# A change to a kernel

A Trainium2 kernel in raw Bass. Each change is traced through the code before it is run; then its result is given, and at the end why.

## The inputs

From the reference program:

~~~python
D_MODEL = 1024
BATCH = 1
SEQ = 1024
DEPTH = 1
DEC_BATCH = 8
DEC_SEQ = 8
PAST_LEN = 8192
PAGE_SIZE = 128
RW_HEAD = 64
RW_HEADS = D_MODEL // 128
RW_DIM = RW_HEADS * RW_HEAD
RW_DECAY_LORA = 64
RW_A_LORA = 64
RW_GATE_LORA = 128
RW_LN_EPS = 64e-5
RW_COLS = 3 * RW_DIM + RW_DECAY_LORA + RW_A_LORA + RW_GATE_LORA
SSM_DIM = D_MODEL
SSM_HEAD = 64
SSM_HEADS = SSM_DIM // SSM_HEAD
SSM_GROUPS = 2
SSM_STATE = 128
SSM_CONV = 4
SSM_CHUNK = 128
SSM_CONV_DIM = SSM_DIM + 2 * SSM_GROUPS * SSM_STATE
SSM_COLS = SSM_DIM + SSM_CONV_DIM + SSM_HEADS
GATE_COLS = 2 * D_MODEL
IN_COLS = RW_COLS + SSM_COLS + GATE_COLS
PEER_HEADS = 8
PEER_NKEYS = 128
PEER_EXPERTS = PEER_NKEYS * PEER_NKEYS
PEER_TOPK = 16
PEER_DKEY = 256
PEER_BLOCK = 128
NORM_EPS = 1e-6
kernel_name = 'rwkv7_mamba2_peer_hybrid_step'
~~~

The reference program's inputs, by name, type and shape:

~~~text
x_prompt: float32 [1, 1024, 1024]
x_sample: float32 [8, 8, 1024]
c_prompt: float32 [1, 1024]
c_sample: float32 [8, 1024]
state_shift: float32 [1, 8, 1024]
state_wkv: float32 [1, 8, 8, 64, 64]
state_conv: float32 [1, 8, 3, 1536]
state_ssm: float32 [1, 8, 16, 64, 128]
w_ada: float32 [1, 1024, 6144]
b_ada: float32 [1, 6144]
norm1_g: float32 [1, 1024]
w_in: float32 [1, 1024, 6416]
rw_mu: float32 [1, 1792]
rw_w0: float32 [1, 512]
rw_w2: float32 [1, 64, 512]
rw_a0: float32 [1, 512]
rw_a2: float32 [1, 64, 512]
rw_g2: float32 [1, 128, 512]
rw_k_k: float32 [1, 512]
rw_k_a: float32 [1, 512]
rw_r_k: float32 [1, 8, 64]
rw_ln_w: float32 [1, 512]
rw_ln_b: float32 [1, 512]
ssm_conv_w: float32 [1, 4, 1536]
ssm_conv_b: float32 [1, 1536]
ssm_dt_bias: float32 [1, 16]
ssm_A_log: float32 [1, 16]
ssm_D: float32 [1, 16]
ssm_norm_w: float32 [1, 1024]
w_pa: float32 [1, 512, 1024]
w_pb: float32 [1, 1024, 1024]
w_out: float32 [1, 1024, 1024]
norm2_g: float32 [1, 1024]
peer_wq: float32 [1, 1024, 2048]
peer_keys: float32 [1, 8, 2, 128, 128]
peer_u: float32 [1, 16384, 1024]
peer_v: float32 [1, 16384, 1024]
final_g: float32 [1024]
w_ada_f: float32 [1024, 2048]
b_ada_f: float32 [2048]
~~~

## The kernel

This version passes the check below. Parts that the changes do not touch are left out, as marked.

~~~python
from contextlib import ExitStack
import numpy as np
import concourse.bass as bass
from concourse import mybir
F32 = mybir.dt.float32
F32R = mybir.dt.float32r
I32 = mybir.dt.int32
U32 = mybir.dt.uint32
ALU = mybir.AluOpType
ACT = mybir.ActivationFunctionType
AX = mybir.AxisListType
P = 128
D = 1024
KC = D // P
SEQ = 1024
NSEQ, DSEQ = 8, 8
T = SEQ + NSEQ * DSEQ
TX = 1 + SEQ + NSEQ * (DSEQ + 1)
TXE = TX + TX % 2
NCOND = 1 + NSEQ
RH, RD = 8, 64
RDIM = RH * RD
NPAIR = RDIM // P
SH, SD, SG, SN = 16, 64, 2, 128
# ... lines 25 to 27 left out
RW_TILES = 14
PROJ_TILES = 50
XBC_TILES = 12
XBC0, RW0, Z0, GATE0, DT0 = 0, 12, 26, 34, 50
CL = 64
# ... lines 33 to 36 left out
PH, NK, TOPK = 8, 128, 16
# ... lines 38 to 53 left out
COPY_STRAIGHT, COPY_LOOP, COPY_CHUNK = 1, 2, 3
# ... lines 55 to 59 left out
        self.sem, self.steps, self.n, self.lead = sem, list(steps), len(steps), lead
# ... lines 61 to 70 left out
    def now(self, step, r):
        return r * self.n + (self.n * self.lead + self.steps.index(step) + 1)
# ... lines 73 to 82 left out
def banked(ps):
    return flat(ps[:, :, :])[:, BANKED_AT:BANKED_AT + T]
class Core:
    def __init__(self, nc, ctx, io):
        self.nc, self.ctx, self.io, self.sems, self.old = nc, ctx, io, [], []
    def sem(self, name):
        self.sems.append(self.nc.alloc_semaphore(name=name))
        return self.sems[-1]
    def retire(self, *living):
        self.old += [s_ for s_ in self.sems if s_ not in living]
        self.sems = list(living)
# ... lines 94 to 96 left out
    def twin(self, name, shape, at=None):
        if at is None:
            at = self.nc.sbuf_base - 4 * int(np.prod(shape[1:]))
        return self.nc.alloc_sbuf_tensor_at(name, shape, dtype=F32R, offset=at)
    def lasting(self, name, shape, dt=F32):
        return self.ctx.enter_context(self.nc.sbuf_tensor(name, shape, dt))
ADA_FIRST = 16
ADA_STEP = (64 - ADA_FIRST) // NCH
def scale_gain(k, at, g):
# ... lines 106 to 114 stand in the diff
        ce = sb("ce", [P, KC, NCOND])
        w = [sb(f"ada_w{i}", [P, KC, 512]) for i in range(2)]
# ... lines 117 to 128 stand in the diff
        s_par = k.sem("params_loaded")
        s_w = [k.sem(f"ada_w{i}_loaded") for i in range(2)]
        s_x = [k.sem(f"x{i}_loaded") for i in range(4)]
# ... lines 132 to 135 left out
        s_mm = k.sem("ada_matmul_done")
        s_mod = k.sem("ada_mod_done")
        s_row = k.sem("ada_row_copied")
        s_turn = k.sem("ada_row_turned")
# ... lines 140 to 146 left out
        s_last = k.sem("shift_out_gathered")
        k.s_shift_out = k.sem("shift_out_stored")
        N1 = Progress(k.sem("norm1_scaled"), "prompt", "samples")
        MO = Progress(k.sem("norm1_modulated"), "prompt", "samples_scaled", "samples")
        s_h, s_l = k.sem("xe_high_made"), k.sem("xe_low_made")
        G = ADA_FIRST // 4
        with nc.Block() as block:
            @block.sync
            def _(sp):
                def weights(g):
                    if g >= 2:
                        sp.wait_ge(s_mm, g - 1)
                    sp.dma_start(w[g % 2][:, :, :], io["w_ada"][g]).then_inc(s_w[g % 2], 16)
# ... lines 160 to 171 stand in the diff
            def _(act):
                act.wait_ge(s_c, 16)
                nc.scalar.activation(ce[:, :, :], cT[:, :, :], ACT.Exp, scale=-1.0).then_inc(s_exp, 1)
                def row_copy(g):
                    act.wait_ge(s_mm, g + 1)
                    if g >= 2:
                        act.wait_ge(s_turn, g - 1)
                    nc.scalar.activation(row[g % 2][:, :], ps[g % 2][0:NCOND, :], ACT.Copy).then_inc(s_row, 1)
                act.wait_ge(s_xs, 16)
                for kc in range(KC):
                    act.wait_ge(s_x[kc // 2], 16)
# ... lines 183 to 185 left out
                    nc.scalar.activation(sq[:, kc % 2, SEQ:T], xs[:, kc, :], ACT.Square).then_inc(s_sq, 1)
# ... lines 187 to 189 left out
                nc.scalar.activation(rstd[:, :], psn[:, 0:T], ACT.Ln, scale=1.0 / D, bias=k.const[:, 0:1]).then_inc(s_r, 1)
# ... lines 191 to 193 left out
                    row_copy(g)
                act.wait_ge(s_pad, KC + 2)
# ... lines 196 to 201 stand in the diff
                nc.gpsimd.memset(k.ones[:, :], 1.0).then_inc(s_const, 1)
                nc.gpsimd.memset(k.pairones[:, :], 0.0).then_inc(s_const, 1)
# ... lines 204 to 214 left out
                nc.gpsimd.memset(xe[:, :, 0:1], 0.0).then_inc(s_pad, 1)
                nc.gpsimd.memset(xe[:, :, TX:TXE], 0.0).then_inc(s_pad, 1)
                make_masks(k, pool, s_mask)
# ... lines 218 to 226 stand in the diff
                    pe.wait_ge(s_w[g % 2], 16 * (g // 2 + 1))
                    if g >= 2:
                        pe.wait_ge(s_row, g - 1)
                    for kc in range(KC):
                        mm = nc.tensor.matmul(ps[g % 2][0:NCOND, :], cT[:, kc, :], w[g % 2][:, kc, :],
                                              start=kc == 0, stop=kc == KC - 1)
                    mm.then_inc(s_mm, 1)
                def turn(g):
                    pe.wait_ge(s_row, g + 1)
                    if g >= 2:
                        pe.wait_ge(s_mod, g - 1)
                    for m in range(4):
                        mm = nc.tensor.matmul(pst[g % 2][:, m * NCOND:(m + 1) * NCOND], row[g % 2][:, m * P:(m + 1) * P],
                                              k.ident[0:NCOND, 0:NCOND], start=True, stop=True)
                    mm.then_inc(s_turn, 1)
# ... lines 242 to 245 left out
                turn(0)
                pe.wait_ge(s_add, KC - 1)
                for a, b in TOK_CHUNKS_BANKED:
                    mm = nc.tensor.matmul(psn[:, a:b], k.ones[:, :], total[:, a:b], start=True, stop=True)
                mm.then_inc(s_sum, 1)
                for g in range(2, G):
# ... lines 252 to 257 stand in the diff
                dve.wait_ge(s_exp, 1)
                v.tensor_scalar(ce[:, :, :], ce[:, :, :], 1.0, None, ALU.add).then_inc(s_silu, 1)
# ... lines 260 to 263 left out
                for kc in range(1, KC):
# ... lines 265 to 267 left out
                    v.tensor_tensor(total[:, :], sq[:, 0, :] if kc == 1 else total[:, :], sq[:, kc % 2, :], ALU.add).then_inc(s_add, 1)
# ... lines 269 to 321 left out
LOOP_A = 6
A_TILES = XBC_TILES + RW_TILES
# ... lines 324 to 337 left out
class Projection:
    def __init__(self, k, ctx, xh, xl):
        nc = k.nc
        self.k, self.xh, self.xl = k, xh, xl
        sb = lambda n, s, dt=F32: ctx.enter_context(nc.sbuf_tensor(n, s, dt))
        self.w = [sb(f"in_w{i}", [P, KC, P]) for i in range(2)]
        self.wh, self.wl = ([sb(f"in_w_{n}{i}", [P, KC, P], F32R) for i in range(2)] for n in ("high", "low"))
        self.wdt = sb("in_wdt", [P, KC, SH])
        self.wdth, self.wdtl = (sb(f"in_wdt_{n}", [P, KC, SH], F32R) for n in ("high", "low"))
        self.out = [sb(f"in_out{i}", [P, TX]) for i in range(2)]
        self.ps = ctx.enter_context(nc.psum_tensor("in_ps", [P, 5, 512], F32))
        self.s_w = [k.sem(f"in_w{i}_loaded") for i in range(2)]
        self.s_wdt = k.sem("in_wdt_loaded")
        self.s_high = k.sem("in_w_high_made")
        self.s_low = k.sem("in_w_low_made")
        self.s_mm = k.sem("in_tile_multiplied")
        self.s_ev = k.sem("in_tile_evacuated")
# ... lines 355 to 382 stand in the diff
        self.products(self.wh[parity], self.wl[parity], P, parity, (0, 1))
        pe.wait_ge(self.s_ev, t + 2)
        self.products(self.wh[parity], self.wl[parity], P, parity, (2,)).then_inc(self.s_mm, 1)
    def out_of_psum(self, cols, parity):
        ac = self.k.nc.scalar
        n = EXT_CHUNKS[1][1]
        big = flat(self.ps[0:cols, 2 * parity:2 * parity + 2, :])[:, 0:n]
        ac.activation(self.out[parity][0:cols, 0:n], big, ACT.Copy)
        rest = self.ps[0:cols, 4, 256 * parity:256 * parity + TX - n]
        return ac.activation(self.out[parity][0:cols, n:TX], rest, ACT.Copy)
    def evac(self, act, t, parity, earlier):
        act.wait_ge(self.s_mm, t + 1)
        if not isinstance(earlier, int) or earlier:
            act.wait_ge(self.s_st[parity], 16 * earlier)
        self.out_of_psum(P, parity).then_inc(self.s_ev, 1)
# ... lines 398 to 403 stand in the diff
            pool.wait_ge(self.s_w[parity], 16 * earlier + 16)
            pool.wait_ge(self.s_high, one)
            pool.reg_alu(one, one, 1, ALU.max)
            self.split(pool, self.w[parity], self.wh[parity], self.wl[parity], t + 1)
        def store(t, parity):
            pool.wait_ge(self.s_ev, t + 3)
# ... lines 410 to 417 stand in the diff
            for parity in range(2):
                t = 2 * r + parity
                pool.wait_ge(self.s_mm, t + 1)
                split(t + 2, parity, r + 1)
                store(t, parity)
        for t in (PROJ_TILES - 2, PROJ_TILES - 1):
            store(t, t % 2)
        for t in (PROJ_TILES - 2, PROJ_TILES - 1):
# ... lines 426 to 435 stand in the diff
        SIZE = 3 * TX + 13 * T
        arena = ctx.enter_context(nc.sbuf_tensor("pre_arena", [P, SIZE], F32))
# ... lines 438 to 440 left out
        new = c_.take(P, NXBC, NCOND, PADP)
        hp, neg_a = c_.take(SH, 2), c_.take(SH, 1)
        dx = c_.take(SH, TX)
        dkeep, dtx, ex, sq, poly = (c_.take(SH, T) for n in range(5))
# ... lines 445 to 458 left out
        s_dt = k.sem("dt_loaded")
# ... lines 460 to 466 left out
        s_rows_copied = k.sem("in_v_rows_copied")
# ... lines 468 to 470 left out
        s_lx = k.sem("rwp_lora_loaded")
        s_x = k.sem("rwp_x_loaded")
        s_w = k.sem("rwp_weights_loaded")
        s_st = k.sem("rwp_stored")
        s_rkeep = k.sem("rwp_keep_step")
        s_lora = k.sem("rwp_lora_step")
        PE = Progress(k.sem("rwp_pe"), "gate", "zw", "za", "norm", "bonus")
        AC = Progress(k.sem("rwp_act"), "gate", "sw", "a", "lam", "linv", "lprev", "ln", "rn")
        DV = Progress(k.sem("rwp_dve"), "sub", "mix", "kkr", "sq", "cs", "csx", "norm_floor", "am", "kp", "kk",
# ... lines 480 to 485 stand in the diff
                def conv_load(m):
                    pj.stored(sp, XBC0 + m)
                    if m >= 2:
                        sp.wait_ge(CD.sem, CD.now("silu", m - 2))
                        sp.wait_ge(CA.sem, CA.now("new", m - 2))
# ... lines 491 to 499 stand in the diff
                sp.dma_start(state, io["convT"]).then_inc(s_state, 16)
# ... lines 501 to 521 stand in the diff
                sp.dma_start(k.first_chunk, io["rwc"][0]).then_inc(k.s_first_chunk, 16)
# ... lines 523 to 529 stand in the diff
                g.memset(keep[:, :], 1.0).then_inc(s_rkeep, 1)
                pool.wait_ge(s_keep, 1)
                g.memset(dkeep[:, 0:SEQ].rearrange("p (c t) -> p c t", t=SL)[:, :, 0:1], 0.0).then_inc(s_keep, 1)
                g.memset(dkeep[:, SEQ:T].rearrange("p (c t) -> p c t", t=DSEQ)[:, :, 0:1], 0.0).then_inc(s_keep, 1)
                pool.wait_ge(s_rkeep, 1)
                g.memset(keep[:, 0:SEQ].rearrange("p (c t) -> p c t", t=CL)[:, :, 0:1], 0.0).then_inc(s_rkeep, 1)
                g.memset(keep[:, SEQ:T].rearrange("p (c t) -> p c t", t=DSEQ)[:, :, 0:1], 0.0).then_inc(s_rkeep, 1)
                pj.pool_side(pool)
                k.clear_retired()
# ... lines 539 to 545 stand in the diff
                        pj.tile(pe, LOOP_A * r + j, j % 2)
                for t in range(LOOP_A * A_ROUNDS, A_TILES):
                    pj.tile(pe, t, t % 2)
# ... lines 549 to 552 left out
                for r in range(B_ROUNDS):
# ... lines 554 to 567 left out
                            pe.wait_ge(DV.sem, DV.now("sq", r))
# ... lines 569 to 572 left out
                    for j in range(LOOP_A):
                        pj.tile(pe, LOOP_A * r + (A_TILES + j), j % 2)
                        pair_product(r, j)
            @block.scalar
            def _(act):
# ... lines 578 to 594 left out
                with act.Fori(0, NXBC // 2) as r:
                    for h in range(2):
# ... lines 597 to 611 left out
                        act.dma_start(io["xbc"][m][:, SEQ:T].rearrange("p (s t) -> p s t", s=NSEQ),
                                      conv_sample_view(sg[h])[:, :, 0:DSEQ]).then_inc(s_out[h], 16)
                act.wait_ge(s_rows, 2)
                act.dma_start(io["ssd_rows"], rows).then_inc(s_fin, 16)
                act.wait_ge(CA.sem, CA.now("new", NXBC - 1))
                act.dma_start(io["conv_out"], new).then_inc(s_fin, 16)
# ... lines 618 to 639 stand in the diff
                    load(r)
                    def evac(j):
                        pj.evac(act, LOOP_A * r + (A_TILES + j), j % 2, (LOOP_A // 2) * r + (A_TILES + j) // 2)
                    evac(0)
                    act.wait_ge(PE.sem, PE.now("gate", r))
                    ac.activation(gate, pa[:, 0:T], ACT.Copy).then_inc(*AC.inc("gate"))
                    evac(1)
                    act.wait_ge(s_w, 32)
                    act.wait_ge(PE.sem, PE.now("zw", r))
                    act.wait_ge(DV.sem, DV.now("mix", r))
# ... lines 650 to 659 left out
                    act.wait_ge(DV.sem, DV.now("norm_floor", r))
                    ac.activation(rn, rn, ACT.Ln).then_inc(*AC.inc("ln"))
# ... lines 662 to 678 stand in the diff
                v = nc.vector
                n = [0]
# ... lines 681 to 684 left out
                dve.wait_ge(s_dt, 32)
# ... lines 686 to 743 left out
                    v.tensor_tensor(rn, kk, kk, ALU.mult).then_inc(*DV.inc("sq"))
# ... lines 745 to 771 left out
                    v.tensor_tensor(o[3], kp, linv, ALU.mult).then_inc(*DV.inc("outs"))
# ... lines 773 to 819 left out
def in_turn(parts):
    parts = list(parts)
    while parts:
        parts = [p_ for p_ in parts if next(p_, "end") != "end"]
# ... lines 824 to 827 left out
    def __init__(self, k, ctx, tag, h, other=None):
        sb = lambda n, s: ctx.enter_context(k.nc.sbuf_tensor(f"{tag}_{n}{h}", s, F32))
# ... lines 830 to 836 left out
    nc, PE, AC, DV, h = k.nc, b.PE, b.AC, b.DV, ch.h
    ps = b.ps
# ... lines 839 to 878 left out
    nc, PE, AC, h = k.nc, b.PE, b.AC, ch.h
# ... lines 880 to 889 left out
    v, PE, DV, h = k.nc.vector, b.PE, b.DV, ch.h
# ... lines 891 to 916 left out
class RwBuffers:
    def __init__(self, k, ctx, tag, levels, chunks, after_pe, after_act, after_dve, sets=1):
        sb = lambda n, s: ctx.enter_context(k.nc.sbuf_tensor(f"{tag}_{n}", s, F32))
# ... lines 920 to 923 left out
        self.ps = ctx.enter_context(k.nc.psum_tensor(f"{tag}_ps", [P, 8, 512], F32))
        each = lambda steps: [f"{s}_{h}" for h in chunks for s in steps]
        self.PE = Progress(k.sem(f"{tag}_pe"), *in_turn_steps(chunks, ["mt", "m", "tok"], [["mx"], ["xmx"]], levels), *each(after_pe))
        self.AC = Progress(k.sem(f"{tag}_act"), *in_turn_steps(chunks, ["tok"], [["mx"]], levels), *each(after_act))
        self.DV = Progress(k.sem(f"{tag}_dve"), *in_turn_steps(chunks, ["mt", "t0", "xy0"], [["t", "xy"]], levels), *each(after_dve))
class RwSampleInput:
    def __init__(self, k, ctx):
        right = lambda n, s: ctx.enter_context(k.nc.sbuf_tensor(f"rws_{n}", s, F32, side="right"))
        self.k, self.in5, self.S = k, right("in", [P, 5, NPAIR, CL]), right("state", [P, NSEQ, NPAIR, CL])
        self.s_in = k.sem("rws_loaded")
    def load(self, eng):
        io = self.k.io
        eng.dma_start(self.in5[:, :, :, :], io["rwc"][NCH]).then_inc(self.s_in, 16)
        eng.dma_start(self.S[:, :, :, :], io["wkvT"].rearrange("s p a v -> p s a v")).then_inc(self.s_in, 16)
class SsdInput:
    def __init__(self, k, ctx, d, csb0):
        right = lambda n, s: ctx.enter_context(k.nc.sbuf_tensor(f"sp_{n}", s, F32, side="right"))
# ... lines 941 to 944 left out
        self.s_x = [k.sem(f"sp_in{i}_loaded") for i in range(3)]
# ... lines 946 to 958 left out
def phase_rw_prompt(k, rws, ssd):
    nc, io = k.nc, k.io
    BANK_Y, BANK_S, BANK_MOD = 0, 1, 2
    with ExitStack() as ctx:
        b = RwBuffers(k, ctx, "rwc", LEVELS, (0, 1), [], [], [], sets=2)
        PE, AC, DV = b.PE, b.AC, b.DV
# ... lines 965 to 968 left out
        sb = lambda n, s: ctx.enter_context(nc.sbuf_tensor(f"rwc_{n}", s, F32))
        in5 = [k.first_chunk] + [sb(f"in{i}", [P, 5, NPAIR, CL]) for i in range(1, 4)]
        S = sb("state", [P, NPAIR, CL])
        y = [sb(f"y{i}", [P, NPAIR, CL]) for i in range(2)]
        wa, wal = zip(*[(sb(f"ada{i}", [P, KC, ADA_STEP * P]), k.twin(f"rwc_ada_low{i}", [P, KC, ADA_STEP * P])) for i in range(2)])
        wah = [ctx.enter_context(nc.sbuf_tensor(f"rwc_ada_high{i}", [P, KC, ADA_STEP * P], F32R)) for i in range(2)]
# ... lines 975 to 981 left out
        s_rows_copied = k.sem("rwc_v_rows_copied")
        s_init = k.sem("rwc_state_zeroed")
        s_cond = k.sem("rwc_cond_split")
        s_ah = k.sem("rwc_ada_high_made")
        s_al = k.sem("rwc_ada_low_made")
# ... lines 987 to 998 left out
        with nc.Block() as block:
            @block.sync
            def _(sp):
# ... lines 1002 to 1037 left out
                sp.wait_ge(s_rows_copied, 16 * COPY_CHUNK * NCH)
            @block.gpsimd
            def _(pool):
                g = nc.gpsimd
                g.tensor_copy(cond[:, :, 0:NCOND], k.cT[:, :, :]).then_inc(s_cond, 1)
                g.tensor_tensor(fold[:, :], k.ident[0:2 * NCOND, 0:NCOND], k.ident[0:2 * NCOND, NCOND:2 * NCOND], ALU.add).then_inc(s_cond, 1)
                pool.wait_ge(s_cond, 2)
# ... lines 1045 to 1053 stand in the diff
            def _(pe):
                def state_part(r):
                    at = at_of(pe, r)
                    for h, ch in enumerate(b.sets[r % 2]):
                        x = in5[(2 * r + h) % 4]
                        rest = (nc.tensor.matmul(rowp, cond[:, kc, :], part[:, kc, :], start=kc == 0 and part is wah[h],
                                                 stop=kc == KC - 1 and part is wal[h])
                                for kc in range(KC) for part in (wah[h], wal[h]))
# ... lines 1062 to 1074 left out
                        at(DS, f"rhs_{h}")
                        for p_, rows in heads:
# ... lines 1077 to 1083 stand in the diff
                        else:
                            since(pe, DS, "mod_1", r - 1)
# ... lines 1086 to 1195 left out
def phase_rw_samples(k, rws):
    nc, io = k.nc, k.io
    levels = DSEQ.bit_length() - 1
    with ExitStack() as ctx:
# ... lines 1200 to 1202 left out
        PE, AC, DV = b.PE, b.AC, b.DV
        sb = lambda n, s: ctx.enter_context(nc.sbuf_tensor(f"rws_{n}", s, F32))
        in5, S, s_in = rws.in5, rws.S, rws.s_in
# ... lines 1206 to 1214 left out
        with nc.Block() as block:
# ... lines 1216 to 1265 left out
            def _(dve):
# ... lines 1267 to 1270 left out
                src = in5[:, 0:2, :, :].rearrange("p q a t -> p (q a) t").unsqueeze(2)
# ... lines 1272 to 1291 left out
def phase_ssd_prompt(k, ssd, smp, ob, d, z):
    nc, io = k.nc, k.io
    with ExitStack() as ctx:
        sb = lambda n, s: ctx.enter_context(nc.sbuf_tensor(f"sp_{n}", s, F32))
        two = lambda n, s: [sb(f"{n}{i}", s) for i in range(2)]
        inx, rows, csb, s_x, s_in = ssd.inx, ssd.rows, ssd.csb, ssd.s_x, ssd.s_in
# ... lines 1298 to 1305 left out
        S = sb("state", [P, SH, SD])
        ps = ctx.enter_context(nc.psum_tensor("sp_ps", [P, 8, 512], F32))
# ... lines 1308 to 1456 left out
    def load(self, eng):
        io = self.k.io
        eng.dma_start(self.inx[:, :, :], io["xbc"][:, :, SEQ:T].rearrange("a p t -> p a t")).then_inc(self.s_in, 16)
        eng.dma_start(self.rows[:, :, :], io["ssd_rows"][:, :, SEQ:T]).then_inc(self.s_in, 16)
        one_row = io["ssd_rows"][:, 1:2, SEQ:T].rearrange("h o t -> o h t")
        eng.dma_start(self.csb[:, :, :], bc(one_row, [P, SH, NSEQ * DSEQ])).then_inc(self.s_in, 16)
# ... lines 1463 to 1465 left out
        self.wa, self.wal = k.lasting("mg_wa0", [P, NPAIR, P]), k.twin("mg_wa0_rounded", [P, NPAIR, P])
        self.wb, self.wbl = k.lasting("mg_wb0", [P, KC, P]), k.twin("mg_wb0_rounded", [P, KC, P])
        self.s_w = k.sem("mg_w0_loaded")
    def load(self, eng, m, wa, wb, sem):
        eng.dma_start(wa[:, :, :], self.k.io["w_pa"][m]).then_inc(sem, 16)
        eng.dma_start(wb[:, :, :], self.k.io["w_pb"][m]).then_inc(sem, 16)
# ... lines 1472 to 1477 left out
def phase_ssd_samples_and_post(k, smp, oa, ob, d, z, mw):
    nc, io = k.nc, k.io
    L = NSEQ * DSEQ
    GT = KC // SG
    with ExitStack() as ctx:
        sb = lambda n, s: ctx.enter_context(nc.sbuf_tensor(f"ss_{n}", s, F32))
        inx, rows, csb = smp.inx, smp.rows, smp.csb
        y, gate, bonus = ([sb(f"{n}{i}", [P, T]) for i in range(2)] for n in ("y", "gate", "bonus"))
        S = sb("state", [P, NSEQ, SH, SD])
# ... lines 1487 to 1492 left out
        sq, rs = [arena[:, i * T:(i + 1) * T] for i in range(2)], arena[:, 2 * T:3 * T]
# ... lines 1494 to 1498 left out
        ps = ctx.enter_context(nc.psum_tensor("ss_ps", [P, 2, 512], F32))
# ... lines 1500 to 1515 left out
        PE = Progress(k.sem("ss_pe"), "col", "bc", "x", "y")
        AC = Progress(k.sem("ss_act"), "excs", "col", "btok", "dec")
        DV = Progress(k.sem("ss_dve"), "cb", "x", "diff", "end", "ce", "xd", "w", "skip")
# ... lines 1519 to 1565 left out
                    pe.wait_ge(RA.sem, RA.done("sq", p_))
                    product(ps_rw, k.pairones[:, :], rw_rs, True, True).then_inc(*RP.inc("var"))
                def total(i):
                    pe.wait_ge(SQ.sem, SQ.done("sq", i))
# ... lines 1570 to 1803 left out
    nc, io = k.nc, k.io
# ... lines 1805 to 1807 left out
        sb = lambda n, s, dt=F32: ctx.enter_context(nc.sbuf_tensor(f"mg_{n}", s, dt))
# ... lines 1809 to 1811 left out
        wa, wal = zip((mw.wa, mw.wal), both("wa1", [P, NPAIR, P]))
        wb, wbl = zip((mw.wb, mw.wbl), both("wb1", [P, KC, P]))
        wah = [sb(f"wa_high{i}", [P, NPAIR, P], F32R) for i in range(2)]
# ... lines 1815 to 1821 left out
        sq, total, tmp = [oa[:, i, :] for i in range(2)], oa[:, 2, :], oa[:, 3, :]
        ps = [ctx.enter_context(nc.psum_tensor(f"mg_ps{i}", [P, 3, 512], F32)) for i in range(2)]
        pf = [banked(p_) for p_ in ps]
        s_w = [mw.s_w, k.sem("mg_w1_loaded")]
# ... lines 1826 to 1833 left out
        s_x = [k.sem(f"mg_x{i}_loaded") for i in range(2)]
# ... lines 1835 to 1840 left out
        PE = Progress(k.sem("mg_pe"), "a", "b")
        AC = Progress(k.sem("mg_act"), "ga", "gb")
        DV = Progress(k.sem("mg_dve"), "a", "b", "sum")
# ... lines 1844 to 2041 left out
    nc, io = k.nc, k.io
    NQ = 2 * PH
    with ExitStack() as ctx:
        sb = lambda n, s: ctx.enter_context(nc.sbuf_tensor(f"sc_{n}", s, F32))
        w, wh, wl = early.u, early.uh, early.ul
# ... lines 2047 to 2054 left out
        s_w = [k.sem(f"sc_w{i}_loaded") for i in range(2)]
# ... lines 2056 to 2066 left out
        parts = (("gathered", xg, slice(0, TG), slice(0, TG)), ("dense", xd, slice(0, DP), slice(TG, SEQ)),
                 ("samples", xd, slice(DP, TD), slice(SEQ, T)))
        DV = Progress(k.sem("sc_dve"), "max1", "idx1", "rep1", "max2", "idx2")
# ... lines 2070 to 2132 left out
                def split(i):
                    act.wait_ge(s_w[i % 2], 16 * (i // 2 + 1))
                    if i >= 2:
                        act.wait_ge(s_q, i - 1)
                    nc.scalar.activation(wh[i % 2][:, :, :], w[i % 2][:, :, :], ACT.Copy).then_inc(s_wh, 1)
# ... lines 2138 to 2172 left out
                def split(i):
                    dve.wait_ge(s_wh, i + 1)
                    v.tensor_tensor(wl[i % 2][:, :, :], w[i % 2][:, :, :], wh[i % 2][:, :, :].bitcast(F32), ALU.subtract).then_inc(s_wl, 1)
# ... lines 2176 to 2241 left out
    for n, (w, half, kc) in enumerate(passes):
# ... lines 2243 to 2248 left out
        self.s_st = [k.sem(f"eg_act{i}_stored") for i in range(2)]
# ... lines 2250 to 2254 left out
        sb = lambda n, dt=F32: ctx.enter_context(self.k.nc.sbuf_tensor(f"eg_{n}", [P, KC, P], dt))
# ... lines 2256 to 2260 left out
        sb = lambda n, s, dt=F32: ctx.enter_context(self.k.nc.sbuf_tensor(f"eg_{n}", s, dt))
# ... lines 2262 to 2270 left out
    def banks(self, ctx, tag, count=RING):
        ps = [ctx.enter_context(self.k.nc.psum_tensor(f"{tag}_psa{i}", [P, 512], F32)) for i in range(count)]
        self.ps = [ps[i % count] for i in range(self.RING)]
    def exists(self, g):
        return not isinstance(g, int) or g < self.count + 2
    def load(self, sp, g, par):
        if isinstance(g, int):
            g %= self.count
        sp.dma_start(self.u[par % 2][:, :, :], self.k.io["u"][g]).then_inc(self.s_u[par % 2], 16)
# ... lines 2280 to 2312 left out
    def products(self, pe, g, par):
        pe.wait_ge(self.UL.sem, self.UL.now("all", g))
        pe.wait_ge(self.GE.sem, self.GE.earlier("all", self.RING, g))
        for mm in group_products(self.k.nc, self.ps[par], self.uh[par], self.ul[par], self.x, 0, TG):
            last = mm
            yield
        last.then_inc(*self.PU.inc("all"))
# ... lines 2320 to 2334 left out
        sb = lambda n, s, dt=F32: ctx.enter_context(nc.sbuf_tensor(f"tk_{n}", s, dt))
# ... lines 2336 to 2348 left out
        ps = [ctx.enter_context(nc.psum_tensor(f"tk_ps{i}", [P, 512], F32)) for i in range(2)]
# ... lines 2350 to 2352 left out
        PE = Progress(k.sem("tk_pe"), "turned")
# ... lines 2354 to 2510 left out
def phase_spread(k, early, selT):
    nc, io = k.nc, k.io
# ... lines 2513 to 2519 left out
    with ExitStack() as ctx:
        sb = lambda n, s, dt=F32: ctx.enter_context(nc.sbuf_tensor(f"wt_{n}", s, dt))
# ... lines 2522 to 2526 left out
        ps = ctx.enter_context(nc.psum_tensor("wt_ps", [P, BANKS, BATCH, NK], F32))
# ... lines 2528 to 2531 left out
        s_st = [k.sem(f"wt_stored{i}") for i in range(2)]
# ... lines 2533 to 2535 left out
        PE = Progress(k.sem("wt_matmul"), *batches)
# ... lines 2537 to 2645 left out
def phase_experts(k, first, x, where, gates, acc, acc_tok):
    nc, io = k.nc, k.io
    with ExitStack() as ctx:
        sb = lambda n, s, dt=F32: ctx.enter_context(nc.sbuf_tensor(f"ex_{n}", s, dt))
# ... lines 2650 to 2669 left out
        outs = [f"d{n}" for n in range(KC)]
# ... lines 2671 to 2694 left out
        with nc.Block() as block:
            @block.sync
            def _(sp):
                def load(r, more=True):
                    for s in range(2):
                        if not more:
                            sp.sem_inc(s_u[s], 16)
                            continue
                        sp.wait_ge(UL.sem, UL.now(f"u{s}", r - 1))
                        sp.dma_start(u[s][:, :, :], io["u"][2 * r + s]).then_inc(s_u[s], 16)
                    for s in range(2):
                        if more:
                            sp.wait_ge(VL.sem, VL.now(f"v{s}", r - 1))
                        sp.dma_start(vt[s][:, :], io["v"][2 * r + s]).then_inc(s_v[s], 16)
                    for s in range(2):
                        if more:
                            sp.wait_ge(MU.sem, MU.now(f"w{s}", r - 1))
                        grp = 2 * r + s
                        sl = slice(grp, grp + 1) if isinstance(grp, int) else bass.ds(grp, 1)
                        sp.dma_start(g[s][:, :, :], io["weights"][:, :, sl, :].rearrange("b p e t -> p b (e t)")).then_inc(s_g[s], 16)
# ... lines 2715 to 2718 left out
            def _(pool):
# ... lines 2720 to 2723 left out
                def turn(r, par):
                    pool.wait_ge(s_zero, one)
                    pool.reg_alu(one, one, 1, ALU.max)
                    pool.wait_ge(SX.sem, SX.earlier(f"x{NSLOT - 1}", 2, r))
                    nc.gpsimd.tensor_copy(here[par][:, :, :], where[:, :, bass.ds(SLOTS * r, SLOTS)]).then_inc(s_here, 1)
                    pool.wait_ge(s_here, r + 1)
                    pool.reg_alu(one, one, 1, ALU.max)
                    for i in range(NSLOT):
                        j, t = divmod(i, GTILES)
                        pool.wait_ge(SX.sem, SX.before(f"x{i}", r))
                        pool.reg_alu(one, one, 1, ALU.max)
                        pool.indirect_dma_start(rows[i][:, :], None, table, index(here[par][:, t, j:j + 1]),
                                                element_offset=ROW_RUNS[t][0]).then_inc(s_row[i], 16)
# ... lines 2737 to 2807 left out
            def _(dve):
                v = nc.vector
                subtract = lambda out, in0, in1: v.tensor_tensor(out, in0, in1, ALU.subtract)
# ... lines 2811 to 2898 left out
def phase_final(k, acc, acc_tok):
    nc, io = k.nc, k.io
    with ExitStack() as ctx:
        sb = lambda n, s: ctx.enter_context(nc.sbuf_tensor(f"fin_{n}", s, F32))
        x, y, tmp = sb("x", [P, KC, T]), sb("y", [P, KC, T]), sb("tmp", [P, NSEQ * DSEQ])
        sq, rstd = sb("sq", [P, 2, T]), sb("rstd", [P, T])
        turned = [ctx.enter_context(nc.psum_tensor(f"fin_turn{i}", [P, TG], F32)) for i in range(2)]
        pf = banked(ctx.enter_context(nc.psum_tensor("fin_ps", [P, 3, 512], F32)))
        s_x = [k.sem(f"fin_x1_{m}_loaded") for m in range(KC)]
# ... lines 2908 to 2915 left out
        s_st = k.sem("fin_stored")
        smp = lambda ap: ap.rearrange("p (s t) -> p s t", s=NSEQ)
        with nc.Block() as block:
# ... lines 2919 to 2928 left out
            def _(pe):
                def turn(m):
                    if m >= 2:
                        pe.wait_ge(s_res, 4 * (m - 1))
                    for t in range(GTILES):
                        mm = nc.tensor.transpose(turned[m % 2][:, t * P:(t + 1) * P], acc_tok[:, t, m * P:(m + 1) * P], k.ident[:, :])
                    mm.then_inc(s_turn, 1)
# ... lines 2936 to 2991 left out
def program(nc, io):
    with ExitStack() as ctx:
# ... lines 2994 to 3007 left out
        with ExitStack() as until_merge:
# ... lines 3009 to 3019 left out
            k.shift_out = k.lasting("shift_out", [P, KC, NCOND])
            first_ctx = ExitStack()
# ... lines 3022 to 3031 stand in the diff
            k.s_z = [k.sem(f"ssd_z{i}_loaded") for i in range(2)]
            k.s_rw_in = [k.sem(f"ro_in{i}_loaded") for i in range(2)]
            ssd_ctx = ExitStack()
            ssd = SsdInput(k, ssd_ctx, d, csb0)
            with ExitStack() as rws_ctx:
# ... lines 3037 to 3042 left out
            with nc.sbuf_tensor("ssd_z", [P, KC, T], F32) as z:
# ... lines 3044 to 3049 left out
            rstd = until_scores.enter_context(nc.sbuf_tensor("norm2_rstd", [P, T], F32, side="right"))
            with nc.sbuf_tensor("mg_oa_high", [P, NPAIR, T], F32, side="right") as xa:
# ... lines 3052 to 3054 left out
        with ExitStack() as mixer:
# ... lines 3056 to 3061 left out
            with nc.sbuf_tensor("x_gathered_high", [P, KC, TG], F32R) as xgh, \
                    nc.sbuf_tensor("x_gathered_low", [P, KC, TG], F32R) as xgl:
                xg = [xgh, xgl]
                with nc.sbuf_tensor("selT", [P, 3, TD], F32) as selT:
                    early.buffers(early_ctx, xg)
                    with nc.sbuf_tensor("val", [P, NTILE, 2 * PH, TOPK], F32) as val, \
                            nc.sbuf_tensor("idx", [P, NTILE, 2 * PH, TOPK], U32) as idx:
# ... lines 3069 to 3085 left out
def _arrays(x):
# ... lines 3087 to 3092 left out
    wa = np.concatenate([f("w_ada")[0], f("w_ada_f")], axis=1)
# ... lines 3094 to 3156 left out
~~~

## The check

Each version is built for the chip and then run in the instruction-level simulator with its race detector on. The run must end, and the outputs must be finite and agree with the reference within bounds. A version can fail by a data race, a semaphore race, a deadlock, NaN or inf, wrong values, a read of memory that it has not written, or a refusal by the build. The simulator fills memory that was never written with NaN and refuses most reads of bytes that still belong to an earlier tile.

## Change 1, to the kernel above

~~~diff
--- before.py
+++ after.py
@@ -106,9 +106,10 @@
     return k.nc.vector.scalar_tensor_tensor(out=k.mod[:, at:at + 8, :], in0=k.mod[:, at:at + 8, :], scalar=1.0,
                                             in1=bc(k.par[:, PCOLS[g]].unsqueeze(2), [P, 8, NCOND]),
                                             op0=ALU.add, op1=ALU.mult)
-def phase_start(k, xh, xl):
+def phase_start(k, pj, low_at):
     nc, io = k.nc, k.io
     NSMP = NSEQ * DSEQ
+    xh, xl = pj.xh, pj.xl
     with ExitStack() as ctx:
         sb = lambda n, s, dt=F32: ctx.enter_context(nc.sbuf_tensor(n, s, dt))
         cT = k.cT
@@ -117,12 +118,13 @@
         row = [sb(f"ada_row{i}", [NCOND, 512]) for i in range(2)]
         xe = sb("xe", [P, KC, TXE])
         xs = sb("x_samples", [P, KC, NSMP])
-        sq = sb("norm1_sq", [P, 2, T])
-        total = sb("norm1_sq_sum", [P, T])
+        sq = nc.alloc_sbuf_tensor_at("norm1_sq", [P, 2, T], dtype=F32, offset=low_at)
+        total = nc.alloc_sbuf_tensor_at("norm1_sq_sum", [P, T], dtype=F32, offset=low_at + 8 * T)
         rstd = sb("norm1_rstd", [P, T])
         ps = [ctx.enter_context(nc.psum_tensor(f"ada_ps{i}", [P, 512], F32)) for i in range(2)]
-        pst = [ctx.enter_context(nc.psum_tensor(f"ada_pst{i}", [P, 512], F32)) for i in range(2)]
-        psn = banked(ctx.enter_context(nc.psum_tensor("norm1_ps", [P, 3, 512], F32)))
+        pst_both = ctx.enter_context(nc.psum_tensor("ada_pst", [P, 2, 256], F32))
+        pst = [pst_both[:, i, :] for i in range(2)]
+        psn = banked(pj.ps[:, 0:3, :])
         smp = lambda kc: xe[:, kc, 1 + SEQ:TX].rearrange("p (s t) -> p s t", s=NSEQ)
         smp_in = lambda kc: xs[:, kc, :].rearrange("p (s t) -> p s t", s=NSEQ)
         s_c = k.sem("cond_loaded")
@@ -160,12 +162,14 @@
                 sp.dma_start(cT[:, :, :], io["cT"]).then_inc(s_c, 16)
                 sp.dma_start(k.par[:, :], io["params"]).then_inc(s_par, 16)
                 weights(0)
+                sp.dma_start(pj.wdt[:, :, :], io["w_dt"]).then_inc(pj.s_wdt, 16)
                 sp.dma_start(xs[:, :, :], io["xT"][:, :, SEQ:T]).then_inc(s_xs, 16)
                 for i in range(4):
                     sp.dma_start(xe[:, 2 * i:2 * i + 2, 1:1 + SEQ], io["xT"][:, 2 * i:2 * i + 2, 0:SEQ]).then_inc(s_x[i], 16)
                 sp.dma_start(k.shift_sb[:, :, :], io["shiftT"]).then_inc(s_sh, 16)
                 for g in range(1, G):
                     weights(g)
+                pj.load(sp, 0, 0)
                 sp.wait_ge(s_last, 2)
                 sp.dma_start(io["shift_out"], k.shift_out[:, :, :]).then_inc(k.s_shift_out, 16)
             @block.scalar
@@ -196,6 +200,8 @@
                 for kc in range(KC):
                     act.wait_ge(MO.sem, MO.done("samples", kc))
                     nc.scalar.activation(xh[:, kc, :], xe[:, kc, :], ACT.Copy).then_inc(s_h, 1)
+                nc.scalar.activation(k.shift_out[:, :, 0:1], xe[:, :, SEQ:SEQ + 1], ACT.Copy).then_inc(s_last, 1)
+                nc.scalar.activation(k.shift_out[:, :, 1:NCOND], xe[:, :, 1 + SEQ + DSEQ:TX:DSEQ + 1], ACT.Copy).then_inc(s_last, 1)
             @block.gpsimd
             def _(pool):
                 nc.gpsimd.memset(k.ident[:, :], 0.0).then_inc(s_const, 1)
@@ -218,9 +224,9 @@
                 pool.wait_ge(s_sh, 16)
                 for kc in range(KC):
                     nc.gpsimd.tensor_copy(smp(kc)[:, :, 0], k.shift_sb[:, kc, :]).then_inc(s_pad, 1)
+                pj.first_split(pool)
                 pool.wait_ge(MO.sem, MO.done("samples", KC - 1))
-                nc.gpsimd.tensor_copy(k.shift_out[:, :, 0:1], xe[:, :, SEQ:SEQ + 1]).then_inc(s_last, 1)
-                nc.gpsimd.tensor_copy(k.shift_out[:, :, 1:NCOND], xe[:, :, 1 + SEQ + DSEQ:TX:DSEQ + 1]).then_inc(s_last, 1)
+                pj.second_split(pool)
             @block.tensor
             def _(pe):
                 def group(g):
@@ -252,6 +258,7 @@
                     group(g)
                     turn(g - 1)
                 turn(G - 1)
+                pj.dt_product(pe, lambda kc: pe.wait_ge(s_l, kc + 1))
             @block.vector
             def _(dve):
                 v = nc.vector
@@ -355,28 +362,33 @@
         self.s_st = [k.sem(f"in_stored{i}") for i in range(2)]
         self.s_dt = k.sem("in_dt_step")
         self.s_dtst = k.sem("in_dt_stored")
+        self.sems = [*self.s_w, self.s_wdt, self.s_high, self.s_low, self.s_mm, self.s_ev, *self.s_st, self.s_dt, self.s_dtst]
     def stored(self, eng, t):
         eng.wait_ge(self.s_st[t % 2], 16 * (t // 2 + 1))
     def load(self, sp, t, slot):
+        if isinstance(t, int) and RW0 <= t < A_TILES:
+            t = RW0 + (t - RW0 - 2) % RW_TILES
         sp.dma_start(self.w[slot][:, :, :], self.k.io["w_in"][t]).then_inc(self.s_w[slot], 16)
     def split(self, pool, raw, high, low, count):
         g = self.k.nc.gpsimd
         g.tensor_copy(high[:, :, :], raw[:, :, :]).then_inc(self.s_high, 1)
         pool.wait_ge(self.s_high, count + 1)
         g.tensor_tensor(low[:, :, :], raw[:, :, :], high[:, :, :].bitcast(F32), ALU.subtract).then_inc(self.s_low, 1)
-    def products(self, wh, wl, cols, parity, parts):
+    def products(self, wh, wl, cols, parity, parts, ready=None):
         def at(part):
             a, b = EXT_CHUNKS[part]
             return self.ps[0:cols, 4, 256 * parity:256 * parity + b - a] if part == 2 else self.ps[0:cols, 2 * parity + part, 0:b - a]
         passes = [(w, x, kc) for kc in range(KC) for w, x in ((wh, self.xh), (wh, self.xl), (wl, self.xh))]
         for n, (w, x, kc) in enumerate(passes):
+            if ready and n % 3 == 0:
+                ready(kc)
             for part in parts:
                 a, b = EXT_CHUNKS[part]
                 mm = self.k.nc.tensor.matmul(at(part), w[:, kc, :], x[:, kc, a:b], start=n == 0, stop=n == len(passes) - 1)
         return mm
-    def dt_product(self, pe):
+    def dt_product(self, pe, ready):
         pe.wait_ge(self.s_low, 1)
-        self.products(self.wdth, self.wdtl, SH, 1, (0, 1, 2)).then_inc(self.s_dt, 1)
+        self.products(self.wdth, self.wdtl, SH, 1, (0, 1, 2), ready).then_inc(self.s_dt, 1)
     def tile(self, pe, t, parity):
         pe.wait_ge(self.s_low, t + 2)
         pe.wait_ge(self.s_ev, t + 1)
@@ -398,6 +410,9 @@
     def first_split(self, pool):
         pool.wait_ge(self.s_wdt, 16)
         self.split(pool, self.wdt, self.wdth, self.wdtl, 0)
+    def second_split(self, pool):
+        pool.wait_ge(self.s_w[0], 16)
+        self.split(pool, self.w[0], self.wh[0], self.wl[0], 1)
     def pool_side(self, pool):
         io = self.k.io
         def split(t, parity, earlier):
@@ -410,8 +425,7 @@
             pool.dma_start(io["proj"][t], self.out[parity][:, :]).then_inc(self.s_st[parity], 16)
         one = pool.alloc_register("in_one")
         pool.reg_mov(one, 1)
-        for t in range(2):
-            split(t, t, 0)
+        split(1, 1, 0)
         pool.wait_ge(self.s_dt, 2)
         pool.dma_start(io["proj"][DT0, 0:SH, :], self.out[1][0:SH, :]).then_inc(self.s_dtst, 16)
         with pool.Fori(0, PROJ_TILES // 2 - 1) as r:
@@ -426,10 +440,9 @@
             self.stored(pool, t)
 def copy_rows(k, eng, g, sem):
     eng.dma_start(k.io["expert_rows"][g][:, ROW_V:ROW_V + D], k.io["v"][g]).then_inc(sem, 16)
-def phase_inputs(k, xh, xl):
+def phase_inputs(k, pj):
     nc, io = k.nc, k.io
     with ExitStack() as ctx:
-        pj = Projection(k, ctx, xh, xl)
         keep = ctx.enter_context(nc.sbuf_tensor("pre_keep", [P, T], F32))
         rp = ctx.enter_context(nc.sbuf_tensor("rwp_rp", [P, NPAIR * 8], F32))
         lw = ctx.enter_context(nc.sbuf_tensor("rwp_lw", [P, NPAIR, 2, P], F32))
@@ -480,6 +493,9 @@
                       "b", "rk", "ends", "outs", "bonus")
         NST = 7
         c = EXP_NEG_HALF
+        def store_chunks(eng, r, n, src):
+            eng.dma_start(io["rwc"][:, :, n, r, :].rearrange("c p t -> p c t"),
+                          src.rearrange("p (c t) -> p c t", t=CL)).then_inc(s_st, 16)
         with nc.Block() as block:
             @block.sync
             def _(sp):
@@ -491,9 +507,7 @@
                     sp.dma_start(e[m % 2][:, PADP:PADP + SEQ], io["proj"][XBC0 + m, :, 1:1 + SEQ]).then_inc(s_in[m % 2], 16)
                     src = io["proj"][XBC0 + m, :, 1 + SEQ:TX].rearrange("p (s t) -> p s t", s=NSEQ)
                     sp.dma_start(conv_sample_view(e[m % 2])[:, :, PADP:], src[:, :, 1:1 + DSEQ]).then_inc(s_in[m % 2], 16)
-                sp.dma_start(pj.wdt[:, :, :], io["w_dt"]).then_inc(pj.s_wdt, 16)
-                for t in range(2):
-                    pj.load(sp, t, t)
+                pj.load(sp, 1, 1)
                 sp.dma_start(hp, io["head_params"]).then_inc(s_dt, 16)
                 sp.dma_start(rp[:, :].rearrange("p (a n) -> p a n", n=8), io["rw_params"].rearrange("a p n -> p a n")).then_inc(s_w, 16)
                 sp.dma_start(lw[:, :, :, :], io["lora_w"].rearrange("a p q m -> p a q m")).then_inc(s_w, 16)
@@ -501,21 +515,28 @@
                 sp.wait_ge(pj.s_dtst, 16)
                 sp.dma_start(dx, io["proj"][DT0, 0:SH, :]).then_inc(s_dt, 16)
                 LAG = 3
-                STRAIGHT = XBC_TILES + LAG + 1
+                STRAIGHT = A_TILES - 2
+                COPY_LATE = XBC_TILES + LAG + 1
                 for t in range(STRAIGHT):
                     sp.wait_ge(pj.s_low, t + 2)
                     pj.load(sp, t + 2, t % 2)
                     if LAG <= t < XBC_TILES + LAG:
                         conv_load(t - LAG)
-                    copy_rows(k, sp, t, s_rows_copied)
-                assert k.copied == STRAIGHT * COPY_STRAIGHT + (PROJ_TILES - 2 - STRAIGHT) * COPY_LOOP
+                    for i in range(COPY_STRAIGHT if t < COPY_LATE else COPY_LOOP):
+                        copy_rows(k, sp, t + max(0, t - COPY_LATE) + i, s_rows_copied)
+                assert k.copied == COPY_LATE * COPY_STRAIGHT + (PROJ_TILES - 2 - COPY_LATE) * COPY_LOOP
                 with sp.Fori(0, (PROJ_TILES - 2 - STRAIGHT) // 2) as r:
                     for j in range(2):
                         t = 2 * r + (STRAIGHT + j)
                         sp.wait_ge(pj.s_low, t + 2)
                         pj.load(sp, t + 2, j)
                         for i in range(COPY_LOOP):
-                            copy_rows(k, sp, 2 * COPY_LOOP * r + (STRAIGHT + COPY_LOOP * j + i), s_rows_copied)
+                            copy_rows(k, sp, 2 * COPY_LOOP * r + (2 * STRAIGHT - COPY_LATE + COPY_LOOP * j + i), s_rows_copied)
+                sp.wait_ge(DV.sem, DV.now("mix", NPAIR - 1))
+                store_chunks(sp, NPAIR - 1, 4, q[:, 2, :])
+                sp.wait_ge(DV.sem, DV.now("outs", NPAIR - 1))
+                for n in range(2):
+                    store_chunks(sp, NPAIR - 1, n, o[n])
                 sp.wait_ge(s_rows_copied, 16 * k.copied)
                 sp.wait_ge(k.s_shift_out, 16)
                 sp.wait_ge(s_st, 16 * NST * NPAIR + 16 * NST)
@@ -523,7 +544,6 @@
             @block.gpsimd
             def _(pool):
                 g = nc.gpsimd
-                pj.first_split(pool)
                 g.memset(dkeep, 1.0).then_inc(s_keep, 1)
                 for i in range(2):
                     g.memset(e[i][:, 0:PADP], 0.0).then_inc(s_pad, 1)
@@ -539,7 +559,6 @@
             @block.tensor
             def _(pe):
                 PE.credit(pe)
-                pj.dt_product(pe)
                 pe.wait_ge(pj.s_dt, 2)
                 with pe.Fori(0, A_ROUNDS) as r:
                     for j in range(LOOP_A):
@@ -618,22 +637,21 @@
                 act.wait_ge(s_fin, 32)
                 for h in range(2):
                     act.wait_ge(s_out[h], 32 * (NXBC // 2) + 32)
+                for i in range(2):
+                    pj.stored(act, RW0 + i)
+                    act.dma_start(x[:, i, :], io["proj"][RW0 + i]).then_inc(s_lx, 16)
                 with act.Fori(0, (A_TILES - NXBC) // 2 - 1) as r:
                     for h in range(2):
                         pj.evac(act, 2 * r + (NXBC + 2 + h), h, r + (NXBC // 2 + 1))
-                for t in range(A_TILES - 2, A_TILES):
-                    pj.stored(act, t)
-                for i in range(2):
-                    act.dma_start(x[:, i, :], io["proj"][RW0 + 12 + i]).then_inc(s_lx, 16)
                 def load(r):
                     for i in range(3):
-                        act.dma_start(x[:, i, :], io["proj"][RW0 + 4 * i + r]).then_inc(s_x, 16)
+                        act.dma_start(x[:, i, :], io["proj"][RW0 + 2 + 4 * i + r]).then_inc(s_x, 16)
                 AC.credit(act)
                 act.sem_inc(s_st, 16 * NST)
                 act.wait_ge(s_lora, 2)
                 ac.activation(lora[0:64, 0, :], lora[0:64, 0, :], ACT.Tanh).then_inc(s_lora, 1)
                 ac.activation(lora[:, 1, :], lora[:, 1, :], ACT.Sigmoid).then_inc(s_lora, 1)
-                with act.Fori(0, NPAIR) as r:
+                def turn(r, last):
                     act.wait_ge(DV.sem, DV.before("bonus", r))
                     act.wait_ge(AC.sem, AC.before("rn", r))
                     act.wait_ge(s_st, 16 * NST * r + 16 * NST)
@@ -662,17 +680,19 @@
                     act.wait_ge(AC.sem, AC.now("ln", r))
                     ac.activation(rn, rn, ACT.Exp, scale=-0.5).then_inc(*AC.inc("rn"))
                     evac(4)
-                    act.wait_ge(DV.sem, DV.now("outs", r))
-                    for n in range(4):
-                        act.dma_start(io["rwc"][:, :, n, r, :].rearrange("c p t -> p c t"),
-                                      o[n].rearrange("p (c t) -> p c t", t=CL)).then_inc(s_st, 16)
-                    act.dma_start(io["rwc"][:, :, 4, r, :].rearrange("c p t -> p c t"),
-                                  q[:, 2, :].rearrange("p (c t) -> p c t", t=CL)).then_inc(s_st, 16)
                     act.wait_ge(AC.sem, AC.now("gate", r))
                     act.dma_start(io["rw_gate"][r], gate).then_inc(s_st, 16)
+                    act.wait_ge(DV.sem, DV.now("outs", r))
+                    for n in range(2 if last else 0, 4):
+                        store_chunks(act, r, n, o[n])
+                    if not last:
+                        store_chunks(act, r, 4, q[:, 2, :])
                     act.wait_ge(DV.sem, DV.now("bonus", r))
                     act.dma_start(io["rw_bonus"][r], bonus).then_inc(s_st, 16)
                     evac(5)
+                with act.Fori(0, NPAIR - 1) as r:
+                    turn(r, False)
+                turn(NPAIR - 1, True)
                 act.wait_ge(s_st, 16 * NST * NPAIR + 16 * NST)
             @block.vector
             def _(dve):
@@ -1045,9 +1065,12 @@
                 g.tensor_tensor(cond[:, :, NCOND:2 * NCOND], k.cT[:, :, :], cond[:, :, 0:NCOND].bitcast(F32), ALU.subtract).then_inc(s_cond, 1)
                 for c in range(NCH):
                     pool.wait_ge(s_wa[c % 2], 16 * (c // 2) + 16)
-                    g.tensor_copy(wah[c % 2][:, :, :], wa[c % 2][:, :, :]).then_inc(s_ah, 1)
-                    pool.wait_ge(s_ah, c + 1)
-                    g.tensor_tensor(wal[c % 2][:, :, :], wa[c % 2][:, :, :], wah[c % 2][:, :, :].bitcast(F32), ALU.subtract).then_inc(s_al, 1)
+                    for kc in range(KC):
+                        g.tensor_copy(wah[c % 2][:, kc, :], wa[c % 2][:, kc, :]).then_inc(s_ah, 1)
+                    for kc in range(KC):
+                        pool.wait_ge(s_ah, KC * c + kc + 1)
+                        g.tensor_tensor(wal[c % 2][:, kc, :], wa[c % 2][:, kc, :], wah[c % 2][:, kc, :].bitcast(F32),
+                                        ALU.subtract).then_inc(s_al, 1)
                     if c == 1:
                         k.clear_retired()
             @block.tensor
@@ -1077,7 +1100,7 @@
                             mm = nc.tensor.matmul(four(BANK_U)[rows, p_, :], ch.xy[rows, p_, 1, :], b.rhs[rows, p_, :],
                                                   start=True, stop=True)
                         mm.then_inc(*PS.inc(f"u_{h}"))
-                        pe.wait_ge(s_al, 2 * r + h + 1)
+                        pe.wait_ge(s_al, KC * (2 * r + h + 1))
                         pe.wait_ge(s_cond, 3)
                         if h:
                             at(DS, "mod_0")
@@ -3022,10 +3045,13 @@
             csb0 = first_ctx.enter_context(nc.sbuf_tensor("sp_cs_all0", [P, SH, SL], F32, side="right"))
             k.first_chunk = csb0[:, :, :].rearrange("p h l -> p (h l)")[:, 0:5 * NPAIR * CL].rearrange("p (q a t) -> p q a t", q=5, a=NPAIR)
             k.s_first_chunk = k.sem("rwc_in0_loaded")
-            with nc.sbuf_tensor("xe_high", [P, KC, TXE], F32R) as xh, nc.sbuf_tensor("xe_low", [P, KC, TXE], F32R) as xl:
-                phase_start(k, xh, xl)
-                k.retire(k.s_first_chunk, k.s_shift_out)
-                phase_inputs(k, xh, xl)
+            with nc.sbuf_tensor("xe_high", [P, KC, TXE], F32R) as xh, nc.sbuf_tensor("xe_low", [P, KC, TXE], F32R) as xl, \
+                    ExitStack() as pj_ctx:
+                low_at = nc.sbuf_base - 4 * KC * TXE
+                pj = Projection(k, pj_ctx, xh, xl)
+                phase_start(k, pj, low_at)
+                k.retire(k.s_first_chunk, k.s_shift_out, *pj.sems)
+                phase_inputs(k, pj)
             k.retire(k.s_first_chunk)
             d = k.lasting("ssd_d", [P, KC])
             k.s_d = k.sem("ssd_d_loaded")
~~~

### Trace

1. Hunks in order.
- `phase_start` takes `pj, low_at`; `xh, xl` come from `pj`.
- `norm1_sq` and `norm1_sq_sum` move to fixed addresses at `low_at`. `ada_pst` becomes one [P,2,256] PSUM tensor, and `psn` becomes banks 0 to 2 of `pj.ps`.
- SP loads `wdt` and weight tile 0 early (`s_wdt`, `s_w[0]`).
- `shift_out` copies go from Pool to ACT (`s_last`). Pool gains `first_split` and `second_split`. PE gains `dt_product` gated by `s_l`.
- `Projection` gains `sems`, a tile remap in `load`, `ready`, and `second_split`; `pool_side` keeps only `split(1, 1, 0)`.
- `phase_inputs` gains `store_chunks`, STRAIGHT = 24, COPY_LATE = 16, last stores on SP, an earlier lora load, new `proj` indices, and `turn(r, last)`.
- `phase_rw_prompt` splits `wah`/`wal` per kc; the PE wait on `s_al` is scaled by KC.
- `program` makes `pj` early and retires around its semaphores.

2. Fixed addresses. TX = 1 + 1024 + 72 = 1097, TXE = 1098, T = 1088. `xl` is 4·8·1098 = 35136 bytes, and `low_at` is taken before `Projection` allocates, so it names the start of `xl`. `sq` takes 8704 bytes and `total` 4352, together 13056, which lie in `xl` kc 0 to 2 (13176 bytes). Could `xl` be written while PE still reads `total`? The PE sum increments `s_sum`, ACT makes `rstd` from `psn`, the scaling and modulation follow, then `xh` (`s_h`), then the `s_l` step. The printed ACT `xh` copy waits `MO.done("samples", kc)`, which depends on `rstd`; the low part needs `xh`. Closed by that chain.

3. PSUM total. `pj.ps` has 5 banks, `ada_ps` 2, `ada_pst` 2·256·4 = 2 KiB, which is 1. The sum is 8, so it fits. `psn` uses banks 0 to 2; `dt_product` at parity 1 writes banks 2, 3 and 4. Bank 2 is read by ACT `Ln`, and `dt_product` waits `s_l` ≥ 1, which comes after `rstd`. No conflict there.

4. The two halves of `ada_pst` are now in one bank. `turn(g)` writes `pst[g % 2]` over all 128 partitions, columns 0 to 35 of its half. Its waits are `pe.wait_ge(s_row, g + 1)` and, for g ≥ 2, `pe.wait_ge(s_mod, g - 1)`. The guard on `s_mod` ("ada_mod_done") lets turn(g) go once mods 0 to g−2 are done, which is the double-buffer distance for two separate tensors. Is mod(g−1) finished reading the other half when turn(g) writes?

5. Run by hand, G = 4. turn(1) has no `s_mod` wait at all. turn(2) waits `s_mod` ≥ 1, so mod(1) may still be reading half 1 while PE writes half 0. turn(3) waits `s_mod` ≥ 2, so mod(2) may be reading half 0 while PE writes half 1. Other chains into PE: `s_row` comes from ACT `row_copy`, which waits `s_mm` and `s_turn` only; `s_w` comes from SP `weights`, which waits `s_mm` only; `group` waits `s_row`. None carries mod(g−1).

6. The end is tightest: `group(3)`, `turn(2)`, then `turn(G - 1)` with no group between. turn(3) needs row_copy(3), which ACT can start when group(3) ends, that is, alongside turn(2). mod(2) starts when turn(2) ends. A PE write and a reader of the same bank and the same quadrants are then live together. The Trainium skill's PSUM page says that TensorE writing and VectorE or ScalarE reading one bank × quadrant at once raises a collision, disjoint columns included. The code of `tile` respects this elsewhere: bank 4 is shared by parities, and part 2 waits `s_ev` at `t + 2` rather than `t + 1`. `turn` got no such wait. The body of the mod step is left out, but the reuse guard on `s_mod` shows that it is what frees `pst`. This suspicion stays open as a fault.

7. Split counts. `first_split` leaves `s_high` 1, `s_low` 1; `second_split` waits `s_w[0]` 16 and leaves 2 and 2; `split(1, 1, 0)` brings 3 and 3. `tile(0)` wants `s_low` ≥ 2, and SP at t = 0 wants 2 before reloading slot 0. Consistent. `pj.sems` survive the retire, so `clear_retired` does not touch them.

8. `shift_out` on ACT: `xe` was completed by the `MO` samples steps already waited for in the kc loop, all eight of them. Operands are SBUF. It closes.

9. Tile remap. t = 12, 13 load weight tiles 24, 25; t = 14 to 25 load 12 to 23. Results are stored at `proj[t]`, so lora is `proj[RW0 + i]` and the rest is `RW0 + 2 + 4i + r`, up to 25. The removed wait for tiles 24 and 25: load(0) reads 14, 18, 22 and load(1) reads 15, 19, 23. The evacuations of 24 and 25 wait 12 stores per parity, through 22 and 23. load(2) reads 24, and evac(0) of turn 0 waited 13 stores of parity 0; load(3) reads 25, covered by evac(1). It holds.

10. The early lora wait on tiles 12, 13: Pool stores them after splits 14 and 15, which need loads gated only by `s_low`. No cycle with evac 14.

11. Copies. t < 16 gives rows 0 to 15; t = 16 gives 16, 17; t = 23 gives 30, 31; the loop starts at 2·24 − 16 = 32. Total 16 + 32·2 = 80, equal to the former 16 + 32·2.

12. Last-turn stores. ACT issues n = 2, 3, gate and bonus (4); SP issues n = 4, 0, 1 (3); sum 7 = NST. SP begins after mix of r = 3, which follows ACT's wait for all earlier `s_st`. Whether `q[:, 2, :]` changes after "mix" stands in left-out lines.

13. `s_ah` and `s_al` reach 8 per chunk; PE waits KC·(2r + h + 1). `wal` is a `twin` over `wa`, so a reload must follow PE's use of `wal`. SP's waits are left out.

14. Weighing: the remaining changes balance wherever the printed lines can show it. The fault met first is in `phase_start`: PE `turn(g)` against the mod read of g−1 in the shared `ada_pst` bank, unordered from g = 1 on. The forecast is a PSUM bank conflict reported as a race. The doubt is whether left-out lines or the check's timing view separate the two.

Verdict before the run: it fails with a data race (chance of passing: 34 in 100).

### Result

The version failed with a data race.

~~~text
PsumBankConflict: PSUM bank conflict (core 0): DVE READ(ada_pst) and the earlier PE WRITE(ada_pst) both use PSUM bank 7, partitions 0-31, and nothing orders them: the earlier instruction is PE instruction #35 and engine DVE is only synchronized with PE instructions through #23.
Prior Instruction I-468 :  PE Matmult out=[dt.float32@ada_pst_set+283:[[512, 128], [1, 9]]] in=[dt.float32@ident_set:[[128, 9], [1, 9]], dt.float32@ada_row1_set+384:[[512, 9], [1, 128]]] start_tensor_calc=True stop_tensor_calc=True tile_size=(32, 128) tile_position=(0, 0)  update:S[ada_row_turned]++1
Current Instruction I-624 : DVE TensorTensor wait:S[ada_row_turned]>=1 out=[dt.float32@mod_set:[[576, 128], [1, 36]]] in=[dt.float32@ada_pst_set:[[512, 128], [1, 36]], dt.float32@par_set:[[166, 128], [1, 4], [0, 9]]] op=AluOpType.add  update:S[ada_mod_done]++1
~~~

## Trying a fix

Steps 4 to 6 found this fault. PE instruction #35 updates `ada_row_turned` and writes `ada_pst` from column 283 using `ada_row1`, so it is `turn(1)`; I-624 reads columns 0 to 35 after `ada_row_turned` >= 1, in bank 7. Each turn must wait for the preceding mod.

~~~diff
--- before.py
+++ after.py
@@ -240,6 +240,6 @@
                 def turn(g):
                     pe.wait_ge(s_row, g + 1)
-                    if g >= 2:
-                        pe.wait_ge(s_mod, g - 1)
+                    if g >= 1:
+                        pe.wait_ge(s_mod, g)
                     for m in range(4):
                         mm = nc.tensor.matmul(pst[g % 2][:, m * NCOND:(m + 1) * NCOND], row[g % 2][:, m * P:(m + 1) * P],
~~~

`turn(g)` now starts after mods 0 to g-1, while mod(g) still waits for `turn(g)`, so write and read alternate in the one bank and PSUM stays at 8 banks. The risk is a cycle through left-out DVE lines, if mod(g-1) follows work that needs `turn(g)`; DVE being synchronized only through #23 speaks against that for mod(0). A later fault, such as the early store of `q[:, 2, :]`, may have been hidden. A pass is likely. Chance of passing: 82 in 100.

The patched version passed the check.

The pass confirms the cure: the added order keeps `turn(g)` and the preceding mod read apart in their bank, though the patched version was not run on a chip. "Each turn must wait for the preceding mod" holds only while both halves share a bank; a half moved to bank 3 of `pj.ps`, unused before `dt_product`, is another place to mend; `dt_product` would then have to come after the last mod's read of that bank. The patch gives up the overlap of `turn(g)` with that mod. No cycle through the left-out DVE lines appeared.

## Why change 1 failed

The rule comes from the PSUM page of the Trainium skill: TensorE writing and VectorE reading one bank × quadrant at once collide, even at disjoint columns. Before the change each `pst` was its own [P, 512] tensor, a full bank, so waits sized for two buffers sufficed.

On a chip the overlap would raise `PSUM_COLLISION` with wrong reads by the skill page; whether the two meet in time is not run.

The trace in hindsight. The forecast was right. Steps 4 and 5 decided it, and both hold.

One reason is too narrow: step 10 calls the loads of tiles 14 and 15 "gated only by `s_low`", but SP issues them after `conv_load(8)` and `conv_load(9)`, which wait for stored tiles and for the "silu" and "new" steps. Its conclusion stands, because the conv loop that does the "new" steps comes before the lora wait in ACT's order. The recount agrees: 5 + 2 + 1 = 8 banks, G = 4, 16 + 32·2 = 80 copies, 4 + 3 = 7 stores.

The reported pair is the first one, g = 1. The mod body was left out, and the message settles that DVE does the reading and increments `ada_mod_done`. Steps 2, 12 and 13 rested partly on left-out lines; the pass of the patched version shows that the simulator found no fault there.

To carry over. When two double-buffered PSUM tensors are packed into one 2 KiB bank, recheck every wait that was sized for two banks: where the halves lie on the same 32-partition quadrants, the producer of one half must also be ordered with the reader of the other half.
